# A change to a kernel

A Trainium2 kernel in raw Bass. Each change is traced through the code before it is run; then its result is given, and at the end why.

## The inputs

From the reference program:

~~~python
D_MODEL = 1024
BATCH = 1
SEQ = 512
DEPTH = 2
DEC_BATCH = 1
DEC_SEQ = 64
PAST_LEN = 512
CHUNK = 64
PLE_DIM = 256
HEAD_DIM = 64
NORM_EPS = 1e-6
NEG_BIG = -1e30
TINY = 1e-30
Q_BLOCK = 128
D_FF = 2816
MLA_HEADS = 6
MLA_Q_LORA = 256
MLA_KV_LORA = 128
MLA_NOPE = 64
MLA_ROPE = 32
MLA_V = 64
ROPE_BASE = 10000.0
SWA_HEADS = 6
SWA_KV_HEADS = 2
SWA_WINDOW = 128
SWA_WIN_CHUNKS = SWA_WINDOW // CHUNK
HG_HEADS = 4
HG_KEY = 64
HG_VAL = 64
MLA_IN = MLA_Q_LORA + MLA_KV_LORA + MLA_ROPE
SWA_IN = (SWA_HEADS + 2 * SWA_KV_HEADS) * HEAD_DIM
HG_IN = HG_HEADS * (2 * HG_KEY + 2 * HG_VAL)
D_IN = MLA_IN + SWA_IN + HG_IN
D_MIX = MLA_HEADS * MLA_V + SWA_HEADS * HEAD_DIM + HG_HEADS * HG_VAL
kernel_name = 'hybrid_mla_swa_hgrn2_streaming_step'
_drawn_inputs = setup_inputs
def setup_inputs(seed: int = 0) -> dict:
    key = jax.random.key(seed)
    ks = jax.random.split(key, 40)
    it = iter([ks[j] for j in range(40)])
    nrm = lambda shape, scale: jax.random.normal(next(it), shape, jnp.float32) * scale
    gain = lambda shape: 1.0 + 0.05 * jax.random.normal(next(it), shape, jnp.float32)
    return {
        'x_prompt': nrm((BATCH, SEQ, D_MODEL), 1.0),
        'x_sample': nrm((DEC_BATCH, DEC_SEQ, D_MODEL), 1.0),
        'p_prompt': nrm((DEPTH, BATCH, SEQ, PLE_DIM), 1.0),
        'p_sample': nrm((DEPTH, DEC_BATCH, DEC_SEQ, PLE_DIM), 1.0),
        'cache_mla_ckv': nrm((DEPTH, DEC_BATCH, PAST_LEN, MLA_KV_LORA), 1.0),
        'cache_mla_krope': nrm((DEPTH, DEC_BATCH, PAST_LEN, MLA_ROPE), 1.0),
        'cache_swa_k': nrm((DEPTH, DEC_BATCH, SWA_WINDOW, SWA_KV_HEADS, HEAD_DIM), 1.0),
        'cache_swa_v': nrm((DEPTH, DEC_BATCH, SWA_WINDOW, SWA_KV_HEADS, HEAD_DIM), 1.0),
        'state_hgrn': nrm((DEPTH, DEC_BATCH, HG_HEADS, HG_KEY, HG_VAL), 0.5),
        'ffn1_norm': gain((DEPTH, D_MODEL)),
        'ffn1_up': nrm((DEPTH, D_MODEL, 2 * D_FF), D_MODEL ** -0.5),
        'ffn1_down': nrm((DEPTH, D_FF, D_MODEL), D_FF ** -0.5),
        'mix_norm': gain((DEPTH, D_MODEL)),
        'w_in': nrm((DEPTH, D_MODEL, D_IN), D_MODEL ** -0.5),
        'mla_q_norm': gain((DEPTH, MLA_Q_LORA)),
        'mla_w_uq': nrm((DEPTH, MLA_Q_LORA, MLA_HEADS * (MLA_NOPE + MLA_ROPE)), MLA_Q_LORA ** -0.5),
        'mla_kv_norm': gain((DEPTH, MLA_KV_LORA)),
        'mla_w_ukv': nrm((DEPTH, MLA_KV_LORA, MLA_HEADS * (MLA_NOPE + MLA_V)), MLA_KV_LORA ** -0.5),
        'swa_sinks': nrm((DEPTH, SWA_HEADS), 0.5),
        'hg_lb_logits': nrm((DEPTH, HG_HEADS * HG_KEY), 0.5),
        'hg_out_norm': gain((DEPTH, HG_VAL)),
        'w_out': nrm((DEPTH, D_MIX, D_MODEL), D_MIX ** -0.5),
        'ffn2_norm': gain((DEPTH, D_MODEL)),
        'ffn2_up': nrm((DEPTH, D_MODEL, 2 * D_FF), D_MODEL ** -0.5),
        'ffn2_down': nrm((DEPTH, D_FF, D_MODEL), D_FF ** -0.5),
        'ple_norm': gain((DEPTH, D_MODEL)),
        'ple_gate': nrm((DEPTH, D_MODEL, D_MODEL), D_MODEL ** -0.5),
        'ple_proj': nrm((DEPTH, PLE_DIM, D_MODEL), PLE_DIM ** -0.5),
        'final_norm': gain((D_MODEL,)),
    }
def setup_inputs(seed=0):
    import zlib
    import numpy as np
    out = dict(_drawn_inputs(seed))
    spreads = {}
    factors = {'mla_q_norm': 8.0, 'swa_sinks': 8.0, 'hg_out_norm': 3.408, 'ple_norm': 4.861}
    for name, (base, spread) in spreads.items():
        noise = np.random.default_rng([zlib.crc32(name.encode()), seed]).standard_normal(out[name].shape)
        drawn = base * np.exp(spread * noise) if base else spread * noise
        out[name] = __import__('jax').numpy.asarray(drawn.astype(out[name].dtype))
    for name, factor in factors.items():
        out[name] = (out[name] * factor).astype(out[name].dtype)
    return out
~~~

## The kernel

This version passes the check below. Parts that the changes do not touch are left out, as marked.

~~~python
from contextlib import ExitStack
import numpy as np
import concourse.bass as bass
from concourse import mybir
F32 = mybir.dt.float32
F32R = mybir.dt.float32r
U8 = mybir.dt.uint8
ALU = mybir.AluOpType
ACT = mybir.ActivationFunctionType
AX = mybir.AxisListType
P = 128
DEPTH, D_MODEL, D_FF = 2, 1024, 2816
PROMPT, SAMPLE, PAST = 512, 64, 512
TOK = PROMPT + SAMPLE
HALF = TOK // 2
KD = D_MODEL // P
EPS, TINY = 1e-6, 1e-30
CHUNK_W = KD * P
FF_GROUPS = (8, 8, 6)
ROPE, NOPE = 32, 64
MLA_SCALE = (NOPE + ROPE) ** -0.5
SWA_SCALE = 64 ** -0.5
NEG = -1e30
FAR = 1e33
W_SLOTS, RAW_SLOTS, AHEAD = 4, 2, 3
# ... lines 26 to 42 left out
PAR = dict(mix=0, ffn2=8, ple=16, next=24, q_norm=32, kv_norm=34, hg_out=35, sink=36)
PAR_W = 42
# ... lines 45 to 54 left out
def plan():
    stored, items, uses, freed, raw = {}, {}, {}, [], {}
# ... lines 57 to 62 left out
        stored[name] = len(stored)
# ... lines 64 to 73 left out
        before = PARTS * PAIR_NO[f, g, q]
# ... lines 75 to 119 left out
DR, CH, US, FREED, RAW, AT_PLACE = plan()
N_DR, N_CH, N_PAIRS = len(DR), len(CH), len(PAIR_NO)
ITEM = {i: name for name, i in CH.items()}
PAD_US = -len(US) % 4
N_US = len(US) + PAD_US
# ... lines 125 to 163 left out
    def __init__(self, ctx, nc, name, per, seed=0):
        self.sem = ctx.enter_context(nc.semaphore(name))
        self.per, self.seed = per, seed
    def at(self, layer, count, more=0):
        return layer * self.per + (count + self.seed) + more
def hybrid_step(nc, x_t, p_t, w_all, uq, ukv, par_d, logits_d, cos_sin, ident_d, ones_d, head_ones_d, comb_d,
# ... lines 170 to 172 left out
    with ctx:
        base = -(-nc.sbuf_base // 64) * 64
        top = [base]
        def place(name, shape, dt=F32, at=None):
            size = int(np.prod(shape[1:])) * (1 if dt == U8 else 4)
            offset = top[0] if at is None else at
            if at is None:
                top[0] += -(-size // 32) * 32
            return nc.alloc_sbuf_tensor_at(name, shape, dt, offset=offset)
        T_BYTES = TOK * 4
        h = place("h", [P, KD, TOK])
        region = [top[0], top[0] + 2 * KD * T_BYTES]
        top[0] += 4 * KD * T_BYTES
        w_hi = place("w_hi", [P, W_SLOTS, CHUNK_W], F32R)
        w_lo = place("w_lo", [P, W_SLOTS, CHUNK_W], F32R)
# ... lines 188 to 190 left out
        par = place("par", [P, PAR_W])
# ... lines 192 to 199 left out
        eps = place("eps", [P, 1])
# ... lines 201 to 222 left out
        gate = place("gate", [P, 2, TOK], at=dense_at)
        val = place("val", [P, 2, TOK], at=dense_at + 2 * T_BYTES)
# ... lines 225 to 230 left out
        S = place("S", [P, 2, N_HG + 2, 64])
# ... lines 232 to 243 left out
        def arena(i):
# ... lines 245 to 257 left out
            m.kr = place(f"kr_{i}", [P, TOK], at=hid_at + T_BYTES)
            m.c_root = place(f"c_root_{i}", [P, TOK], at=hid_at + 2 * T_BYTES)
            m.A = place(f"A_{i}", [P, 2, N_HG, 64], at=hid_at + 3 * T_BYTES)
            m.swvT = place(f"swvT_{i}", [P, TOK], at=hid_at + 5 * T_BYTES)
            m.eG = place(f"eG_{i}", [P, 2, TOK], at=hid_at + 6 * T_BYTES)
            m.lv_q = m.eG
            m.qG = place(f"qG_{i}", [P, 2, TOK], at=hid_lo_at)
            m.fx = place(f"fx_{i}", [P, 2, TOK], at=hid_lo_at + 2 * T_BYTES)
            m.lv_e = place(f"lv_e_{i}", [P, 2, TOK], at=hid_lo_at + 2 * T_BYTES)
            m.vT = place(f"vT_{i}", [P, 2, TOK], at=hid_lo_at + 4 * T_BYTES)
            m.kdT = place(f"kdT_{i}", [P, 2, N_HG, 64], at=hid_lo_at + 4 * T_BYTES)
            m.kd = place(f"kd_{i}", [P, 2, TOK], at=hid_lo_at + 6 * T_BYTES)
# ... lines 270 to 272 left out
            def over(name, shape):
                t = place(name, shape, at=off[0])
                off[0] += -(-int(np.prod(shape[1:])) * 4 // 32) * 32
                assert off[0] <= xg_at + 2 * KD * T_BYTES
                return t
            m.kT = over(f"kT_{i}", [P, 2, PROMPT + PAST + SAMPLE])
            m.qT = over(f"qT_{i}", [P, 2, TOK])
            m.prob = over(f"prob_{i}", [P, 2, 2, 512])
            m.probT = over(f"probT_{i}", [P, 2, 2, 512])
            m.scaled_id = over(f"scaled_id_{i}", [P, 2, 2, P])
            m.stat = over(f"stat_{i}", [P, 2, 8])
# ... lines 284 to 292 stand in the diff
            return 2 * (u % (2 if beside_hgrn(u) else 4))
        def beside_hgrn(u):
            return US["ckv"] <= u <= US["swq2"]
        def hg_bank(name):
            return 6 - 2 * (STEPS.index(name) % 2)
        def hg_flat(name):
# ... lines 299 to 309 left out
        def ev(name, per, seed=0):
            return Event(ctx, nc, name, per, seed)
# ... lines 312 to 321 left out
        made = ev("made", N_US, 8)
# ... lines 323 to 332 left out
        inverted = ev("inverted", 4)
        passed = ev("passed", 0)
        const_in = ev("const_in", 0)
        gain_in = ev("gain_in", 0)
        x_in = [ev(f"x_in{t}", 0) for t in range(KD)]
        x_sq = ev("x_sq", 0)
# ... lines 339 to 344 stand in the diff
        last_sq = ev("last_sq", 0)
        last_sum = ev("last_sum", 0)
        last_root = ev("last_root", 0)
        last_inv = ev("last_inv", 0)
        lb_step = ev("lb_step", 0)
        lb_exp = ev("lb_exp", 0)
# ... lines 351 to 405 left out
        h_emb = ev("h_emb", 8)
        y_done = ev("y_done", 0)
        token_half = (slice(0, HALF), slice(HALF, TOK))
        stored = ev("stored", 16 * 10)
# ... lines 410 to 472 left out
        def _(sp):
            m = arenas[0]
            def load(layer, name, wait=True):
                place, no = RAW[name]
                if no > 1 or layer:
                    sp.wait_ge(wlo_ready.sem, wlo_ready.at(layer - (no == 1), BEFORE[name] + 1))
                sp.dma_start(raw_home(name), w_all[layer * N_DR + DR[name]]).then_inc(raw_in[place].sem, 16)
            load(0, ORDER[0])
            for t in range(1, KD, 2):
                sp.dma_start(h[:, t, :], x_t[:, t, :]).then_inc(x_in[t].sem, 16)
            load(0, ORDER[1])
            for dst, src in ((ones[:, :], ones_d), (cs[:, :], cos_sin), (ident[:, :], ident_d),
                             (head_ones[:, :], head_ones_d), (comb[:, :, :], comb_d), (dist[:, :], dist_d),
                             (diag[:, :], diag_d), (lbl[:, :, :], logits_d)):
                sp.dma_start(dst, src).then_inc(const_in.sem, 16)
            for L, m in enumerate(arenas):
                inputs = DR["ffn1.2.up6"]
                for name in ORDER[0 if L else RAW_SLOTS:inputs]:
                    if name == "ffn1.0.down2":
                        sp.wait_ge(made.sem, made.at(L, US["ffn1.0.up8"] + 1))
                    load(L, name)
                sp.wait_ge(made.sem, made.at(L, US["ffn1.2.up0"] + 1))
                if L == 0:
                    sp.dma_start(mask_f[:, :, :], mask_d).then_inc(mask_in.sem, 16)
                sp.dma_start(par[:, :], par_d[L]).then_inc(layer_in.sem, 16)
                sp.dma_start(uq_w[:, :, :, :], uq[L]).then_inc(layer_in.sem, 16)
                sp.dma_start(ckv[:, PROMPT:PROMPT + PAST], ckv_c[L]).then_inc(layer_in.sem, 16)
                sp.dma_start(swk[:, PROMPT:PROMPT + 128], swk_c[L]).then_inc(layer_in.sem, 16)
                sp.dma_start(swv[:, 4, :], swv_c[L]).then_inc(layer_in.sem, 16)
                sp.dma_start(S[:, :, S_SAMPLE, :], hg_s[L]).then_inc(layer_in.sem, 16)
# ... lines 503 to 505 left out
                sp.wait_ge(made.sem, made.at(L, US["swq2"] + 1))
                for a in range(2):
                    sp.dma_start(m.kT[64:96, a, PROMPT:PROMPT + PAST], krope_c[L]).then_inc(late_in.sem, 16)
                sp.dma_start(m.kT[96:100, :, :], late_k_d).then_inc(late_in.sem, 16)
                sp.dma_start(m.qT[96:100, :, :], late_q_d).then_inc(late_in.sem, 16)
                sp.dma_start(m.ukv_w[:, :, :], ukv[L]).then_inc(late_in.sem, 16)
                sp.wait_ge(c_norm.sem, c_norm.at(L, 5))
                sp.dma_start(ckv_o[L, :, 0:PROMPT], ckv[:, 0:PROMPT]).then_inc(stored.sem, 16)
                sp.dma_start(ckv_o[L, :, PROMPT:TOK], ckv[:, PROMPT + PAST:]).then_inc(stored.sem, 16)
                sp.dma_start(krope_o[L], krs[64:96, :]).then_inc(stored.sem, 16)
                sp.wait_ge(drained.sem, drained.at(L, US["swq2"] + 1))
                sp.dma_start(swk_o[L, 0], swk[:, PROMPT - 128:PROMPT]).then_inc(stored.sem, 16)
                sp.dma_start(swk_o[L, 1], swk[:, PROMPT + 64:]).then_inc(stored.sem, 16)
                sp.dma_start(swv_o[L, 0], swv[:, 3, :]).then_inc(stored.sem, 16)
                sp.dma_start(swv_o[L, 1, 0:64], swv[64:128, 4, :]).then_inc(stored.sem, 16)
                sp.dma_start(swv_o[L, 1, 64:128], swv[0:64, 5, :]).then_inc(stored.sem, 16)
                sp.wait_ge(S_ready.sem, S_ready.at(L, S_ready.per))
                sp.dma_start(hg_o[L, 0], S[:, :, N_HG - 2, :]).then_inc(stored.sem, 16)
                sp.dma_start(hg_o[L, 1], S[:, :, S_SAMPLE + 1, :]).then_inc(stored.sem, 16)
                sp.wait_ge(stored.sem, stored.at(L, stored.per))
                by_itself(sp)
                for name in ORDER[n_mix:]:
                    if name == "ffn2.2.up6":
# ... lines 529 to 539 stand in the diff
            act.dma_start(par[:, :], par_d[DEPTH]).then_inc(gain_in.sem, 16)
            for t in range(0, KD, 2):
                act.dma_start(h[:, t, :], x_t[:, t, :]).then_inc(x_in[t].sem, 16)
            act.wait_ge(zeroed.sem, 1)
            act.activation(first_use[:, :], zero[:, 0:1], ACT.Copy)
            def split_hi(layer, n):
                s, name = n % W_SLOTS, ITEM[n]
# ... lines 547 to 556 left out
                if n >= W_SLOTS or layer:
                    signal, count = FREED[(n - W_SLOTS) % N_CH]
                    signal = made if signal == "made" else part_made
                    act.wait_ge(signal.sem, signal.at(layer - (n < W_SLOTS), count))
                if at is None:
                    act.activation(w_hi[:, s, :], raw_home(name), ACT.Copy).then_inc(whi_ready.sem, 1)
                else:
                    count = len(ITEM_PARTS[i])
                    act.activation(item_slot(w_hi, n, count), item_raw(q, i), ACT.Copy).then_inc(whi_ready.sem, 1)
# ... lines 566 to 570 left out
            def root(layer, use, scale, out, k):
                act.wait_ge(made.sem, made.at(layer, US[use] + 1))
# ... lines 573 to 585 left out
            for t in range(KD):
                act.activation(sq8[:, t, :], h[:, t, :], ACT.Square).then_inc(x_sq.sem, 1)
# ... lines 588 to 590 left out
            def ffn(L, f):
                for g, pairs in enumerate(FF_GROUPS):
# ... lines 593 to 601 left out
                    for t in range(pairs):
# ... lines 603 to 615 left out
                        if not split:
                            act.activation(m.hid_hi[:, t, :], val[:, b, :], ACT.Copy).then_inc(hidhi_ready.sem, 1)
# ... lines 618 to 623 left out
                        if f == "ffn2" and g == 2 and t == 3:
                            act.wait_ge(p_in.sem, p_in.at(L, 16))
                            act.activation(p_hi[:, :, :], p_raw[:, :, :], ACT.Copy).then_inc(p_split.sem, 1)
# ... lines 627 to 634 left out
                    for t in range(KD):
                        step(L, CH[f"{f}.{g}.down{t}"])
                        act.wait_ge(drained.sem, drained.at(L, US[f"{f}.{g}.down{t}"] + 1))
                        if f == "ffn1" and t == 0:
                            act.wait_ge(layer_in.sem, layer_in.at(L, layer_in.per))
                        xg_split(t, PAR["mix"] if f == "ffn1" else PAR["ple"], m)
            def mixer_inputs(L):
                for name in W_IN:
# ... lines 643 to 645 left out
                    if name == "q0":
                        act.wait_ge(drained.sem, drained.at(L, US["f1"] + 1))
                        act.activation(m.fx[:, :, :], m.fx[:, :, :], ACT.Exp, scale=-1.0).then_inc(f_exp.sem, 1)
# ... lines 649 to 653 left out
                    if name == "i1":
                        act.wait_ge(G_ready.sem, G_ready.at(L, G_ready.per))
# ... lines 656 to 716 left out
            def softmax_exp(L, u):
# ... lines 718 to 723 left out
                for a in range(1 if v == 4 else 2):
                    if kind == "swa":
                        ins = act.activation(m.prob[:, b, a, 0:nk + 1], score[:, b, a, 0:nk + 1], ACT.Exp,
                                             bias=m.stat[:, b, 2 + a:3 + a], scale=SWA_SCALE,
# ... lines 728 to 730 left out
                    elif v < 4:
                        act.activation(m.prob[:, b, a, 0:nk], s_pair(x)[:, a, 0:nk], ACT.Exp,
                                       bias=m.stat[:, b, 2 + a:3 + a], scale=MLA_SCALE,
                                       accum_out=m.stat[:, b, 4 + a:5 + a]).then_inc(s_free[x % 2].sem, 1)
                    else:
                        act.activation(flat[:, 0:nk], s_flat(x)[:, 0:nk], ACT.Exp, bias=m.stat[:, b, 2:3],
                                       scale=MLA_SCALE, accum_out=m.stat[:, b, 4:5]).then_inc(s_free[x % 2].sem, 2)
# ... lines 738 to 749 left out
            def outputs(L, pair, part):
                cols = out_cols[part]
                act.wait_ge(pv_done.sem, pv_done.at(L, VARIANTS * pair + 4 + part))
                act.activation(m.out_raw[:, out_tile(pair), cols], out_flat[:, cols], ACT.Copy).then_inc(out_copied.sem, 1)
# ... lines 754 to 756 left out
            def attention(L):
# ... lines 758 to 762 left out
                for u in range(UNITS):
                    if u + 1 < UNITS:
                        copy_t(L, u + 1)
                    if u == MEAN_SQUARES:
                        for j in range(2):
                            x = X["M", j]
                            made_wait(act, L, x)
                            act.activation(halves(m.tmp[:, j, :]), s_pair(x)[:, :, 0:HALF], ACT.Sqrt,
                                           bias=eps[:, 0:1]).then_inc(s_free[x % 2].sem, 2)
# ... lines 772 to 779 left out
                    if u == 0:
                        act.wait_ge(O_out.sem, O_out.at(L, 4))
                        act.activation(m.tmp[:, 0:2, :], hk[:, :, :], ACT.Square).then_inc(O_sq.sem, 1)
                    if u == HEAD_HI:
                        act.wait_ge(O_norm.sem, O_norm.at(L, 6))
                        act.activation(m.hid_hi[:, 6:8, :], hk[:, :, :], ACT.Copy).then_inc(O_hi.sem, 1)
                outputs(L, PAIRS - 1, 1)
            for L, m in enumerate(arenas):
# ... lines 788 to 792 left out
                for t in range(KD):
                    step(L, CH[f"out{t}"])
                    act.wait_ge(drained.sem, drained.at(L, US[f"out{t}"] + 1))
                    xg_split(t, PAR["ffn2"], m)
                ffn(L, "ffn2")
                follows = L + 1 < DEPTH
                def handed_on(t):
                    act.wait_ge(h_emb.sem, h_emb.at(L, t + 1))
                    xg_split(t, PAR["next"], arenas[L + 1])
                for half in range(2):
                    step(L, CH[f"proj{half}"])
                    for t in range(4 * half, 4 * half + 4):
                        step(L, CH[f"gate{t}"])
                        if t == 0:
# ... lines 807 to 812 stand in the diff
                        act.activation(gate[:, t % 2, :], gate[:, t % 2, :], ACT.Sigmoid) \
# ... lines 814 to 826 stand in the diff
            dve.memset(eps[:, :], EPS).then_inc(drained.sem, 4)
            dve.memset(sink8[:, :], 0.0)
            dve.memset(lb[:, :], 0.0)
            dve.memset(zero[:, :], 0.0).then_inc(zeroed.sem, 1)
            def split_lo(layer, n):
                s, at = n % W_SLOTS, pair_item(ITEM[n])
                dve.wait_ge(whi_ready.sem, whi_ready.at(layer, n + 1))
                if at is None:
                    dve.tensor_tensor(w_lo[:, s, :], raw_home(ITEM[n]), w_hi[:, s, :].bitcast(F32),
                                      ALU.subtract).then_inc(wlo_ready.sem, 1)
                else:
                    _, _, q, i = at
                    count = len(ITEM_PARTS[i])
                    dve.tensor_tensor(item_slot(w_lo, n, count), item_raw(q, i),
                                      item_slot(w_hi, n, count).bitcast(F32), ALU.subtract).then_inc(wlo_ready.sem, 1)
            def step(layer, n):
                if n + AHEAD < N_CH:
                    split_lo(layer, n + AHEAD)
                elif layer + 1 < DEPTH:
                    split_lo(layer + 1, n + AHEAD - N_CH)
            def inverse(layer, use, roots, out, early=None):
                dve.wait_ge(root_done.sem, root_done.at(layer, roots))
                if early is None:
                    dve.reciprocal(out, out).then_inc(drained.sem, 1)
                    dve.wait_ge(drained.sem, drained.at(layer, US[use] + 1))
                else:
                    dve.reciprocal(out, out).then_inc(inverted.sem, 1)
                    dve.wait_ge(inverted.sem, inverted.at(layer, early))
            def scaled(layer, u, out, more=0):
                dve.wait_ge(made.sem, made.at(layer, u + 1, more * 4))
# ... lines 857 to 879 left out
            def limits():
# ... lines 881 to 890 left out
                dve.reciprocal(lbt[:, 3, :], lbt[:, 3, :]).then_inc(lb_step.sem, 1)
                dve.wait_ge(lb_step.sem, 5)
                dve.tensor_tensor(lbt[:, 1, :], lbt[:, 1, :], lbt[:, 3, :], ALU.mult).then_inc(lb_step.sem, 1)
                dve.tensor_tensor(lbt[:, 2, :], lbt[:, 2, :], lbt[:, 3, :], ALU.mult).then_inc(lb_step.sem, 1)
# ... lines 895 to 899 left out
            def add_product(L, f, g, q, j):
# ... lines 901 to 907 left out
                else:
                    dve.wait_ge(made.sem, made.at(L, v0 + 2 * q + 2))
# ... lines 910 to 920 left out
            def ffn(L, f):
                roots = 1 if f == "ffn1" else 5
                for g, pairs in enumerate(FF_GROUPS):
# ... lines 924 to 933 left out
                    for t in range(pairs):
# ... lines 935 to 954 left out
                        dve.tensor_tensor(to, halves(gated[:, b, :]), to, ALU.mult).then_inc(prod_done.sem, 1)
# ... lines 956 to 990 left out
                    for t in range(KD):
                        u = US[f"{f}.{g}.down{t}"]
                        step(L, CH[f"{f}.{g}.down{t}"])
                        dve.wait_ge(made.sem, made.at(L, u + 1))
                        dve.scalar_tensor_tensor(halves(h[:, t, :]), slot(u), 0.5, halves(h[:, t, :]),
                                                 ALU.mult, ALU.add).then_inc(drained.sem, 1)
# ... lines 997 to 1155 left out
            def products(L, n):
# ... lines 1157 to 1167 left out
                dve.tensor_tensor(part(m.lv_q[:, n % 2, :], True), part(hq[:, j, :], True), part(e, True),
                                  ALU.mult).then_inc(lv_qk.sem, 1)
                dve.tensor_tensor(part(m.lv_k[:, n % 2, :], False), part(hk[:, j, :], False), part(e, False),
                                  ALU.mult).then_inc(lv_qk.sem, 1)
# ... lines 1172 to 1191 left out
            def head_norm(L, u):
                flat = lambda t: t.rearrange("p a n -> p (a n)")
                if u in HEAD_NORM[0:4]:
# ... lines 1195 to 1197 left out
                    dve.reciprocal(part, part).then_inc(O_norm.sem, 1)
                if u == HEAD_NORM[4]:
                    dve.wait_ge(O_norm.sem, O_norm.at(L, 4))
                    dve.scalar_tensor_tensor(flat(hk[:, :, :]), flat(hk[:, :, :]),
                                             par[:, PAR["hg_out"]:PAR["hg_out"] + 1], flat(m.tmp[:, :, :]),
                                             ALU.mult, ALU.mult).then_inc(O_norm.sem, 1)
                if u == HEAD_NORM[5]:
                    dve.wait_ge(O_norm.sem, O_norm.at(L, 5))
                    dve.tensor_tensor(hk[:, :, :], hk[:, :, :], hg[:, :, :], ALU.mult).then_inc(O_norm.sem, 1)
# ... lines 1207 to 1224 left out
            def bias(L, u):
# ... lines 1226 to 1228 left out
                for a in range(2):
# ... lines 1230 to 1240 left out
                    dve.scalar_tensor_tensor(score[rows, b, at, 0:nk], dist[rows, k0:k0 + nk],
                                             -slope / SWA_SCALE, s_pair(x)[rows, a, 0:nk],
                                             ALU.mult, ALU.add).then_inc(s_free[x % 2].sem, 1)
            def bound(L, u):
# ... lines 1245 to 1255 left out
                dve.tensor_scalar(m.stat[:, b, 2:2 + n], m.stat[:, b, 0:n], -SWA_SCALE if kind == "swa" else -MLA_SCALE,
                                  None, ALU.mult).then_inc(bound_done.sem, 1)
            def invert(L, u):
# ... lines 1259 to 1262 left out
                dve.reciprocal(m.stat[:, b, 6:6 + n], m.stat[:, b, 4:4 + n]).then_inc(recip_done.sem, 1)
            def outputs(L, pair, part):
                cols = out_cols[part]
# ... lines 1266 to 1292 left out
            for L, m in enumerate(arenas):
# ... lines 1294 to 1298 left out
                for t in range(KD):
                    step(L, CH[f"out{t}"])
                    u = US[f"out{t}"]
                    dve.wait_ge(made.sem, made.at(L, u + 1))
                    dve.tensor_tensor(halves(h[:, t, :]), slot(u), halves(h[:, t, :]), ALU.add) \
                       .then_inc(drained.sem, 1)
                    if t:
                        xg_rest(L, t - 1, xhi_ready.at(L, 8 + t), PAR["ffn2"], m)
                xg_rest(L, KD - 1, xhi_ready.at(L, 16), PAR["ffn2"], m)
                ffn(L, "ffn2")
                follows = L + 1 < DEPTH
                for half in range(2):
                    step(L, CH[f"proj{half}"])
                    for t in range(4):
                        u = US[f"proj{half}.{t}"]
                        dve.wait_ge(made.sem, made.at(L, u + 1))
                        dve.tensor_copy(halves(pp[:, t, :]), slot(u)).then_inc(drained.sem, 1)
                    for t in range(4 * half, 4 * half + 4):
                        step(L, CH[f"gate{t}"])
                        u = US[f"gate{t}"]
                        if t == 0:
                            inverse(L, "ple.norm", 6, r[:, :], 4)
                        if t == KD - 1 and not follows:
                            continue
                        last = 1 if t == 0 else PAD_US if t == KD - 1 else 0
                        scaled(L, u, halves(gate[:, t % 2, :])).then_inc(drained.sem, 1 + last)
                        if t and follows:
                            xg_rest(L, t - 1, xhi_ready.at(L, 24 + t), PAR["next"], arenas[L + 1])
                        dve.wait_ge(sig_done.sem, sig_done.at(L, t + 1))
                        dve.tensor_tensor(val[:, t % 2, :], gate[:, t % 2, :], pp[:, t % 4, :], ALU.mult) \
                           .then_inc(emb_mul.sem, 1)
                        dve.wait_ge(emb_mul.sem, emb_mul.at(L, t + 1))
                        dve.tensor_tensor(h[:, t, :], h[:, t, :], val[:, t % 2, :], ALU.add) \
                           .then_inc(h_emb.sem, 1)
# ... lines 1333 to 1357 stand in the diff
            def square(t, sq_count, acc_count):
                if t == 0:
                    pool.tensor_tensor(acc[:, :], h[:, 0, :], h[:, 0, :], ALU.mult).then_inc(acc_done.sem, 1)
                    return
                pool.wait_ge(acc_done.sem, acc_count)
                pool.tensor_tensor(sq[:, :], h[:, t, :], h[:, t, :], ALU.mult).then_inc(sq_done.sem, 1)
                pool.wait_ge(sq_done.sem, sq_count)
                pool.tensor_tensor(acc[:, :], acc[:, :], sq[:, :], ALU.add).then_inc(acc_done.sem, 1)
            def squares(L, set_no, wait, norm, count=KD):
                for t in range(count):
                    wait(t)
                    if t == 0:
                        pool.wait_ge(made.sem, made.at(L, US[norm] + 1))
                    square(t, sq_done.at(L, 7 * set_no + t), acc_done.at(L, 8 * set_no + t))
            def scale_identity(L, u):
# ... lines 1373 to 1380 left out
                pool.tensor_tensor(m.scaled_id[:, b, 0:n, :], ident[:, :].unsqueeze(1).to_broadcast([P, n, P]),
                                   m.stat[:, b, 6:6 + n].unsqueeze(2).to_broadcast([P, n, P]), ALU.mult) \
                    .then_inc(id_ready.sem, 1)
            def combine_weights(L, f, g, q):
# ... lines 1385 to 1391 left out
                for no, (to, x, y, op, i) in enumerate(steps):
                    if q:
                        pool.wait_ge(wlo_ready.sem, wlo_ready.at(L, CH[f"{f}.{g}.pair{q - 1}.{i}"] + 1))
# ... lines 1395 to 1397 left out
            def combine_hidden(L, f, g, t):
# ... lines 1399 to 1406 left out
                pool.tensor_tensor(part(T3), keep[:, k, HALF:TOK], second, ALU.subtract).then_inc(t_done.sem, 1)
                pool.wait_ge(t_done.sem, t_done.at(L, done + 1))
                pool.tensor_tensor(part(T2), keep[:, k, 0:HALF], part(T3), ALU.subtract).then_inc(t_done.sem, 1)
# ... lines 1410 to 1419 left out
            for L, m in enumerate(arenas):
# ... lines 1421 to 1423 left out
                pool.wait_ge(made.sem, made.at(L, US["mix.norm"] + 1))
                pool.wait_ge(drained.sem, drained.at(L, US["ckv"] + 1))
                for lo, hi, to in ((0, PROMPT, 0), (PROMPT, TOK, PROMPT + PAST)):
                    c = ckv[:, to:to + hi - lo]
                    pool.tensor_tensor(acc[:, lo:hi], c, c, ALU.mult).then_inc(c_sq.sem, 1)
                for j, dst in enumerate((sq, m.cq1_sq)):
                    pool.wait_ge(drained.sem, drained.at(L, US[f"cq{j}"] + 1))
                    pool.tensor_tensor(dst[:, :], cq[:, j, :], cq[:, j, :], ALU.mult).then_inc(c_sq.sem, 1)
# ... lines 1432 to 1436 left out
                        .then_inc(k_placed.sem, 1)
                for u in range(UNITS):
                    scale_identity(L, u)
                squares(L, 1, lambda t: pool.wait_ge(drained.sem, drained.at(L, US[f"out{t}"] + 1)), "cq.norm")
                ffn(L, "ffn2")
                squares(L, 2, lambda t: pool.wait_ge(drained.sem, drained.at(L, US[f"ffn2.2.down{t}"] + 1)),
# ... lines 1443 to 1448 stand in the diff
            pe.sem_inc(made.sem, made.seed)
            pe.wait_ge(zeroed.sem, 1)
            for _ in range(WARM):
                pe.matmul(ps[0:64, 7, 0:64], zero[:, :], zero[:, :], start=True, stop=True)
            for parity in range(2):
                pe.sem_inc(s_free[parity].sem, 2)
# ... lines 1455 to 1460 left out
            def dense(n, u, src_hi, src_lo, kts, w_at=lambda k: k * P, wait=None):
                s = n % W_SLOTS
                for k in kts:
                    if wait is not None:
                        wait(k)
                    wh, wl = (w[:, s, w_at(k):w_at(k) + P] for w in (w_hi, w_lo))
                    for i, (w, m) in enumerate(((wh, src_hi), (wh, src_lo), (wl, src_hi))):
                        for c in range(2):
                            ins = pe.matmul(ps[:, bank(u) + c, 0:HALF], w, m[:, k, c * HALF:(c + 1) * HALF],
                                            start=(k == kts[0] and i == 0), stop=(k == kts[-1] and i == 2))
                return ins
            def down_pair(L, f, g, q):
                grp, v0 = split_group(f, g), US[f"{f}.{g}.down0"]
                n = CH[f"{f}.{g}.pair{q}.0"]
                for j, (_, item, weight, op, _) in enumerate(PRODUCTS):
                    i, s = OPS * q + j, (n + item) % W_SLOTS
# ... lines 1477 to 1483 left out
                    for k in range(4):
                        if q == 0:
                            pe.wait_ge(ops_ready.sem, ops_ready.at(L, ready_at + 2 * k))
                        wh, wl = (w[:, s, off + P * k:off + P * k + P] for w in (w_hi, w_lo))
                        for e, (w, x) in enumerate(((wh, m.ops_hi), (wh, ops_lo), (wl, m.ops_hi))):
                            ins = pe.matmul(ps[:, product_bank(v0, i), 0:HALF], w, x[:, op, k, :],
                                            start=(k == 0 and e == 0), stop=(k == 3 and e == 2))
# ... lines 1491 to 1496 stand in the diff
                if layer == 0 and use == "ffn1.norm":
                    pe.wait_ge(const_in.sem, 16 * 8)
                pe.wait_ge(acc_done.sem, acc_count)
                for c in range(2):
                    ins = pe.matmul(ps[:, bank(u) + c, 0:HALF], ones[:, :], acc[:, c * HALF:(c + 1) * HALF],
                                    start=True, stop=True)
                ins.then_inc(made.sem, 1)
# ... lines 1504 to 1506 left out
            def ffn(L, f):
                set_no = 0 if f == "ffn1" else 2
                for g, pairs in enumerate(FF_GROUPS):
                    c0, u0 = CH[f"{f}.{g}.up0"], US[f"{f}.{g}.up0"]
                    def four(i, c, u, first):
                        for q in range(4):
# ... lines 1513 to 1515 left out
                            dense(c + q, uq_, m.xg_hi, m.xg_lo, KT, wait=wait).then_inc(made.sem, 1)
# ... lines 1517 to 1530 left out
                    with pe.Fori(0, KD // 4) as i:
                        for q in range(4):
# ... lines 1533 to 1536 left out
                            dense(d0 + q, v0 + q, m.hid_hi, m.hid_lo, tuple(range(pairs)), wait=wait) \
                                .then_inc(made.sem, 1)
            def mixer_inputs(L):
                for name in W_IN:
# ... lines 1541 to 1547 left out
                    dense(n, u, m.xg_hi, m.xg_lo, KT, wait=wait).then_inc(made.sem, 1)
# ... lines 1549 to 1552 left out
                    if name == "swk":
# ... lines 1554 to 1559 left out
                        ins.then_inc(made.sem, 1)
                    if name == "swv":
                        small_sum(L, "cq.norm", [sq[:, :], m.cq1_sq[:, :]], ones[:, :], c_sq.at(L, 4))
                    if name == "g0":
# ... lines 1564 to 1567 left out
                        turn_blocks(m.swvT[:, :], bank(u)).then_inc(made.sem, 1)
# ... lines 1569 to 1575 left out
            def small_sum(L, use, srcs, lhs, count):
# ... lines 1577 to 1583 left out
                ins.then_inc(made.sem, 1)
# ... lines 1585 to 1619 left out
            def level(L, n, b0):
# ... lines 1621 to 1626 left out
                if n < 2:
                    pe.wait_ge(S_ready.sem, S_ready.at(L, S_ready.per))
# ... lines 1629 to 1680 left out
            def project(L, pr):
                if pr == 0:
                    pe.wait_ge(k_placed.sem, k_placed.at(L, 2))
                    pe.wait_ge(late_in.sem, late_in.at(L, late_in.per))
# ... lines 1685 to 1794 left out
            for L, m in enumerate(arenas):
# ... lines 1796 to 1806 left out
                for t in range(KD):
                    ready(L, CH[f"out{t}"], US[f"out{t}"])
                    dense(CH[f"out{t}"], US[f"out{t}"], m.hid_hi, m.hid_lo, mixed,
                          wait=split if t == 0 else None).then_inc(made.sem, 1)
                ffn(L, "ffn2")
                pe.wait_ge(p_ready.sem, p_ready.at(L, 1))
                for half in range(2):
                    n = CH[f"proj{half}"]
                    for t in range(4):
                        u = US[f"proj{half}.{t}"]
                        ready(L, n, u)
                        dense(n, u, p_hi, p_lo, (0, 1), lambda k, t=t: (2 * t + k) * P).then_inc(made.sem, 1)
                    for t in range(4 * half, 4 * half + 4):
# ... lines 1820 to 1825 stand in the diff
                            norm(L, "ple.norm", L * 32 + 32)
            L, b0 = DEPTH - 1, bank(SUM_SLOT)
            pe.wait_ge(drained.sem, drained.at(L, SUM_SLOT + 1))
            pe.wait_ge(acc_done.sem, acc_done.at(L, 8 * 3 + KD - 1))
            for c, cols in enumerate(token_half):
                pe.matmul(ps[:, b0 + c, 0:HALF], ones[:, :], acc[:, cols], start=True, stop=False)
            for c, cols in enumerate(token_half):
                pe.wait_ge(last_sq.sem, c + 1)
                pe.matmul(ps[:, b0 + c, 0:HALF], ones[:, :], val[:, 0, cols], start=False, stop=True) \
# ... lines 1835 to 1837 left out
def _weights(a):
    out = np.zeros((DEPTH * N_DR, P, CHUNK_W), np.float32)
    for i in range(DEPTH):
        def put(name, block):
            out[i * N_DR + DR[name], :, :block.shape[1]] = block
        for f in ("ffn1", "ffn2"):
            up, down = a[f + "_up"][i], a[f + "_down"][i]
            j = 0
            for g, pairs in enumerate(FF_GROUPS):
# ... lines 1847 to 1861 left out
        cols = {"ckv": w[:, 256:384], "kr": np.concatenate([kr, swapped, kr, swapped], axis=1),
# ... lines 1863 to 1915 left out
def kernel(**inputs):
# ... lines 1917 to 1920 left out
        both = np.concatenate([prompt, sample], axis=0).T
        return both.reshape(-1, P, TOK).transpose(1, 0, 2)
    par = np.zeros((DEPTH + 1, P, PAR_W), np.float32)
# ... lines 1924 to 1976 left out
~~~

## The check

Each version is built for the chip and then run in the instruction-level simulator with its race detector on. The run must end, and the outputs must be finite and agree with the reference within bounds. A version can fail by a data race, a semaphore race, a deadlock, NaN or inf, wrong values, a read of memory that it has not written, or a refusal by the build. The simulator fills memory that was never written with NaN and refuses most reads of bytes that still belong to an earlier tile. The race detector takes semaphore waits and drains, with what follows from them, as order. Queue order serves between TensorE's matmuls and transposes, except in the row-tile case below; on another engine it does not order a compute instruction's write after an earlier compute instruction's read, whatever the distance. It also counts as data races, when nothing orders them, two engines on one PSUM bank and 32-partition quadrant, reads included; two matmuls from different row tiles of one tiling mode into one bank and quadrant; and two Pool instructions in which different Q7 cores both read or both write the same 16 partitions, the cores being counted from each operand's start partition. A wait on an engine's compute instruction covers its earlier compute instructions. Most reads of SBUF or PSUM bytes last written under another tensor's name are refused, padding included.

## Change 1, to the kernel above

~~~diff
--- before.py
+++ after.py
@@ -284,9 +284,12 @@
             m.ukv_w = over(f"ukv_w_{i}", [P, 3, 256])
             return m
         arenas = [arena(i) for i in range(DEPTH)]
+        hg_gain = place("hg_gain", [P, 4, TOK], at=region[0] + KD * T_BYTES)
         sq8 = place("sq8", [P, KD, TOK], at=region[1] + KD * T_BYTES)
         ps = ctx.enter_context(nc.psum_tensor("ps", [P, 8, 512], F32))
         SUM_SLOT = US["gate5"]
+        ROOT_SLOT = US["gate6"]
+        POOL_TILES = (4, 2)
         def slot(u):
             return ps[:, bank(u):bank(u) + 2, 0:HALF]
         def bank(u):
@@ -339,6 +342,10 @@
         zeroed = ev("zeroed", 0)
         x_add = ev("x_add", 0)
         last_gate = ev("last_gate", 0)
+        first_half = ev("first_half", 0)
+        last_r = ev("last_r", 0)
+        gained = ev("gained", 0)
+        y_pool = ev("y_pool", 0)
         last_sig = ev("last_sig", 0)
         last_mul = ev("last_mul", 0)
         last_h = ev("last_h", 0)
@@ -529,11 +536,15 @@
                         sp.wait_ge(made.sem, made.at(L, US["ffn2.2.up0"] + 1))
                         sp.dma_start(p_raw[:, :, :], p_t[L]).then_inc(p_in.sem, 16)
                     load(L, name)
-            for c in range(2):
-                for t in range(KD):
-                    sp.wait_ge(y_done.sem, KD * c + t + 1)
-                    sp.dma_start(y_t[:, t, token_half[c]], m.y[:, t, token_half[c]]).then_inc(stored.sem, 16)
-            sp.wait_ge(stored.sem, DEPTH * stored.per + 16 * 2 * KD)
+            for c, mine in enumerate(POOL_TILES):
+                made_y = sum(KD - n for n in POOL_TILES[:c])
+                for t in range(mine, KD, 2):
+                    sp.wait_ge(y_done.sem, made_y + t - mine + 2)
+                    sp.dma_start(y_t[:, t:t + 2, token_half[c]], m.y[:, t:t + 2, token_half[c]]).then_inc(stored.sem, 16)
+                for t in range(0, mine, 2):
+                    sp.wait_ge(y_pool.sem, sum(POOL_TILES[:c]) + t + 2)
+                    sp.dma_start(y_t[:, t:t + 2, token_half[c]], m.y[:, t:t + 2, token_half[c]]).then_inc(stored.sem, 16)
+            sp.wait_ge(stored.sem, DEPTH * stored.per + 16 * KD)
         @block.scalar
         def _(act):
             m = arenas[0]
@@ -807,6 +818,10 @@
                             root(L, "ple.norm", 1.0, r[:, :], 0)
                         if t and follows:
                             handed_on(t - 1)
+                        if 0 < t <= 4 and not follows:
+                            act.wait_ge(h_emb.sem, h_emb.at(L, t))
+                            act.activation(hg_gain[:, t - 1, :], h[:, t - 1, :], ACT.Copy,
+                                           scale=par[:, PAR["next"] + t - 1:PAR["next"] + t]).then_inc(gained.sem, 1)
                         if t == KD - 1 and not follows:
                             continue
                         act.wait_ge(drained.sem, drained.at(L, US[f"gate{t}"] + 1))
@@ -814,13 +829,27 @@
                            .then_inc(sig_done.sem, 1)
                 if follows:
                     handed_on(KD - 1)
-            for c, cols in enumerate(token_half):
+            def last_sigmoid(c):
                 act.wait_ge(last_gate.sem, c + 1)
-                act.activation(gate[:, 1, cols], gate[:, 1, cols], ACT.Sigmoid).then_inc(last_sig.sem, 1)
-            for c, cols in enumerate(token_half):
+                act.activation(gate[:, 1, token_half[c]], gate[:, 1, token_half[c]], ACT.Sigmoid).then_inc(last_sig.sem, 1)
+            def last_square(c):
+                act.wait_ge(last_h.sem, c + 1)
+                act.activation(val[:, 0, token_half[c]], h[:, KD - 1, token_half[c]], ACT.Square).then_inc(last_sq.sem, 1)
+            def last_sqrt(c):
                 act.wait_ge(last_sum.sem, c + 1)
-                act.activation(r[:, cols], slot(SUM_SLOT)[:, c, :], ACT.Sqrt, bias=eps[:, 0:1]) \
+                act.activation(r[:, token_half[c]], slot(SUM_SLOT)[:, c, :], ACT.Sqrt, bias=eps[:, 0:1]) \
                    .then_inc(last_root.sem, 1)
+            def last_copy(c):
+                act.wait_ge(last_inv.sem, c + 1)
+                act.activation(r[:, token_half[c]], slot(ROOT_SLOT)[:, c, :], ACT.Copy).then_inc(last_r.sem, 1)
+            last_sigmoid(0)
+            last_square(0)
+            last_sigmoid(1)
+            last_sqrt(0)
+            last_square(1)
+            last_sqrt(1)
+            last_copy(0)
+            last_copy(1)
         @block.vector
         def _(dve):
             m = arenas[0]
@@ -1333,25 +1362,25 @@
                 if follows:
                     xg_rest(L, KD - 1, xhi_ready.at(L, 32), PAR["next"], arenas[L + 1])
             t, u = KD - 1, US[f"gate{KD - 1}"]
-            dve.wait_ge(made.sem, made.at(DEPTH - 1, u + 1))
             for c, cols in enumerate(token_half):
+                if c == 0:
+                    dve.wait_ge(first_half.sem, 1)
+                else:
+                    dve.wait_ge(made.sem, made.at(DEPTH - 1, u + 1))
                 dve.tensor_tensor(gate[:, 1, cols], slot(u)[:, c, :], r[:, cols], ALU.mult).then_inc(last_gate.sem, 1)
-            for c, cols in enumerate(token_half):
                 dve.wait_ge(last_sig.sem, c + 1)
                 dve.tensor_tensor(val[:, 1, cols], gate[:, 1, cols], pp[:, t % 4, cols], ALU.mult) \
                    .then_inc(last_mul.sem, 1)
                 dve.wait_ge(last_mul.sem, c + 1)
                 dve.tensor_tensor(h[:, t, cols], h[:, t, cols], val[:, 1, cols], ALU.add).then_inc(last_h.sem, 1)
-                dve.wait_ge(last_h.sem, c + 1)
-                dve.tensor_tensor(val[:, 0, cols], h[:, t, cols], h[:, t, cols], ALU.mult).then_inc(last_sq.sem, 1)
             for c, cols in enumerate(token_half):
                 dve.wait_ge(last_root.sem, c + 1)
-                dve.reciprocal(r[:, cols], r[:, cols]).then_inc(last_inv.sem, 1)
+                dve.reciprocal(slot(ROOT_SLOT)[:, c, :], r[:, cols]).then_inc(last_inv.sem, 1)
                 dve.wait_ge(last_inv.sem, c + 1)
-                for t in range(KD):
+                for t in range(POOL_TILES[c], KD):
                     dve.scalar_tensor_tensor(m.y[:, t, cols], h[:, t, cols],
                                              par[:, PAR["next"] + t:PAR["next"] + t + 1],
-                                             r[:, cols], ALU.mult, ALU.mult).then_inc(y_done.sem, 1)
+                                             slot(ROOT_SLOT)[:, c, :], ALU.mult, ALU.mult).then_inc(y_done.sem, 1)
         @block.gpsimd
         def _(pool):
             m = arenas[0]
@@ -1443,6 +1472,11 @@
                         "ffn2.norm")
                 squares(L, 3, lambda t: pool.wait_ge(h_emb.sem, h_emb.at(L, t + 1)), "ple.norm",
                         KD if L + 1 < DEPTH else KD - 1)
+            pool.wait_ge(gained.sem, 4)
+            for c, cols in enumerate(token_half):
+                pool.wait_ge(last_r.sem, c + 1)
+                for t in range(POOL_TILES[c]):
+                    pool.tensor_tensor(m.y[:, t, cols], hg_gain[:, t, cols], r[:, cols], ALU.mult).then_inc(y_pool.sem, 1)
         @block.tensor
         def _(pe):
             m = arenas[0]
@@ -1491,6 +1525,17 @@
                     if j < PARTS:
                         ins.then_inc(part_made.sem, 1)
                 ins.then_inc(made.sem, 2)
+            def by_token_half(n, u):
+                s = n % W_SLOTS
+                for c in range(2):
+                    for k in range(KD):
+                        wh, wl = (w[:, s, k * P:k * P + P] for w in (w_hi, w_lo))
+                        for i, (w, x) in enumerate(((wh, m.xg_hi), (wh, m.xg_lo), (wl, m.xg_hi))):
+                            ins = pe.matmul(ps[:, bank(u) + c, 0:HALF], w, x[:, k, c * HALF:(c + 1) * HALF],
+                                            start=(k == 0 and i == 0), stop=(k == KD - 1 and i == 2))
+                    if c == 0:
+                        ins.then_inc(first_half.sem, 1)
+                ins.then_inc(made.sem, 1 + PAD_US)
             def norm(layer, use, acc_count):
                 u = US[use]
                 free(layer, u)
@@ -1820,6 +1865,9 @@
                         u = US[f"gate{t}"]
                         ready(L, CH[f"gate{t}"], u)
                         last = PAD_US if t == KD - 1 else 0
+                        if t == KD - 1 and L == DEPTH - 1:
+                            by_token_half(CH[f"gate{t}"], u)
+                            continue
                         dense(CH[f"gate{t}"], u, m.xg_hi, m.xg_lo, KT,
                               wait=xg_wait(L * 32 + 25) if t == 0 else None).then_inc(made.sem, 1 + last)
                         if t == 0:
~~~

### Trace

1. The hunks in order.
 - `hg_gain` [P,4,TOK] F32 is placed at `region[0] + KD * T_BYTES`. `ROOT_SLOT = US["gate6"]` and `POOL_TILES = (4, 2)` are new.
 - New events: `first_half`, `last_r`, `gained`, `y_pool`.
 - SP stores y in tile pairs, counting on `y_done` and `y_pool`.
 - ACT makes `hg_gain` for tiles 0..3 in the last layer.
 - The ACT tail is reordered, gains the squares, and gains copies from `slot(ROOT_SLOT)` to `r`.
 - The DVE tail gates by half, writes its reciprocal to PSUM, and computes y for the remaining tiles.
 - Pool computes y for tiles 0..3 in half 0 and tiles 0..1 in half 1.
 - PE adds `by_token_half` for the last gate.

2. SP counts. For c=0, mine=4, made_y=0, so t=4,6 wait for `y_done` 2,4 and t=0,2 wait for `y_pool` 2,4. For c=1, mine=2, made_y=8-4=4, so t=2,4,6 wait for 6,8,10 and t=0 waits for `y_pool` 4+0+2=6. DVE makes 4+6=10 increments and Pool makes 4+2=6. The stores number 4+4=8=KD, each adding 16, which matches `16 * KD`. The stores cover all 8 tiles in both halves.

3. `hg_gain` writes. At t=1..4 ACT waits `h_emb.at(L, t)` and writes tile t-1, giving four `gained` increments; Pool waits for 4. Could this wait close a cycle? Tile t-1 needs `sig_done` for t-1, which ACT issued in its previous trip, and the gate product, which PE makes without ACT's later work. At t=4 ACT has already done `step(L, CH["proj1"])` and `step` for gate4. No cycle appears. The scale operand `par[:, PAR["next"] + t - 1]` is a [P,1] SBUF pointer with the final norm gain, the same columns DVE uses for y.

4. `hg_gain` bytes. It takes tiles 8..11 of region 0. The placement of `m.xg_*`, `hid_at` and `m.y` is in left-out lines. The hand-over writes arena L+1's xg, and the second arena has its hidden tiles in the other region if the regions alternate; then these bytes were hidden-low tiles, whose PE readers precede gate0, and `h_emb` follows gate0's `made`. The printed lines show no conflict here, though the left-out lines decide it.

5. `by_token_half`. For c=0 it runs 8 × 3 = 24 matmuls into `bank(u)`, start only at k=0,i=0, stop at k=7,i=2, then `first_half` +1. For c=1 it does the same in `bank(u)+1`, then `made` +1+PAD_US, the same total as before. DVE reads bank `bank(u)` after `first_half >= 1` while PE writes `bank(u)+1`. Those are separate banks, so no bank conflict arises there.

6. The last gate on DVE and ACT. c=0: gate product, `last_gate` 1, sigmoid, `last_sig` 1, product with `pp`, `last_mul` 1, add to h, `last_h` 1. ACT then squares into `val[:, 0, cols]`; the earlier DVE readers of `val[:, 0]` are covered by `last_h`. Next ACT takes `last_sigmoid(1)`, which needs `last_gate` 2, a DVE instruction not needing ACT's later ones. `last_sqrt(0)` follows PE's sum at `last_sq` 1. Values 1 then 2 are met in order, so no hang shows.

7. `r` reuse. ACT's sqrt for half c writes `r[:, cols]` after `last_sum` c+1, which follows `last_h` c+1, which follows DVE's gate read. DVE's reciprocal reads it after `last_root` c+1. ACT's `last_copy(c)` rewrites it after `last_inv` c+1. Pool reads it after `last_r` c+1. The order is closed for r.

8. `ROOT_SLOT` ownership. gate6 lies one slot after `SUM_SLOT` and one before gate7; with four slots of two banks the three are distinct. No PE product comes after gate7 except the sums in gate5's slot. DVE's own read of gate6 is covered by its later wait on `emb_mul`, so the reciprocal write is ordered after it. The write is fp32 to PSUM by DVE, and the y instruction has one tensor operand in PSUM, which is legal.

9. Who reads `slot(ROOT_SLOT)[:, c, :]` after the reciprocal? DVE: `dve.wait_ge(last_inv.sem, c + 1)`, then for c=0 four `scalar_tensor_tensor` with `slot(ROOT_SLOT)[:, 0, :]` as operand. ACT: `act.wait_ge(last_inv.sem, c + 1)`, then `act.activation(r[...], slot(ROOT_SLOT)[:, c, :], ACT.Copy)`. Both are released by the same increment. Is one ordered against the other? DVE never waits for `last_r`; only Pool does. ACT never waits for `y_done`; only SP does. For c=0, ACT also passes `last_sqrt(1)` first, but that waits on `last_sum` 2, which depends on PE and ACT's square, not on DVE's y instructions.

10. The same question for c=1. DVE issues six y instructions for tiles 2..7 from bank `bank(ROOT_SLOT)+1`, and ACT's `last_copy(1)` reads that bank after `last_inv` 2. DVE's wait for `last_root` 2 precedes the reciprocal and says nothing of ACT's later copy. Again no edge in either direction.

11. Whether two reads matter. The Trainium skill's PSUM page states that ScalarE and VectorE on one bank and quadrant at once raise `PSUM_COLLISION`, reads against reads included, and that the hardware does not arbitrate. Both operands span all 128 partitions of one bank, so every quadrant is shared. The check counts this as a data race, and the simulated values would not matter.

12. The ACT copy(0) against the DVE write for c=1: these use banks +0 and +1, so they do not meet. Pool touches only SBUF, with operands on the same partitions per core. No other fault is established.

13. Weighing. Counts, r ordering and the split gate close. The unordered ACT and DVE reads of the `ROOT_SLOT` bank do not close and exist on every schedule, since no wait joins them. The forecast is a data race of the PSUM-bank kind.

Verdict before the run: it fails with a data race (chance of passing: 5 in 100).

### Result

The version failed with a data race.

~~~text
PsumBankConflict: PSUM bank conflict (core 0): Activation READ(ps) and the earlier DVE READ(ps) both use PSUM bank 6, partitions 0-31, and nothing orders them: the earlier instruction is DVE instruction #1983 and engine Activation is only synchronized with DVE instructions through #1979.
Prior Instruction I-7974 : DVE TensorScalarPtr out=[dt.float32@y_1_154_set+4032:[[4608, 128], [1, 288]]] in=[dt.float32@h_49_set+4032:[[4608, 128], [1, 288]], dt.float32@par_55_set+31:[[42, 128], [1, 1]], dt.float32@ps_set+3072:[[4096, 128], [1, 288]]] op0=AluOpType.mult reverse0=False op1=AluOpType.mult reverse1=False apply_transpose=False is_tensor_scalar_addr=False is_scalar_tensor_tensor=True is_tensor_tensor_scan=False negate_second_output=False  update:S[y_done]++1
Current Instruction I-3844 : ACT Activation wait:S[last_inv]>=1 out=[dt.float32@r_52_set:[[576, 128], [1, 288]]] in=[dt.float32@ps_set+3072:[[4096, 128], [1, 288]], 0, 1, 0] func=ActivationFunctionType.Copy  update:S[last_r]++1
~~~

## Trying a fix

Steps 9 and 10 already found this fault. Bank 6 is `slot(ROOT_SLOT)[:, 0, :]`: #1983 is DVE's tile-7 y instruction (par+31), and #1979 is the reciprocal that `last_inv` counts. ACT's I-3844 copy reads there unordered. Making DVE wait for `last_r` orders the readers in both halves.

~~~diff
--- before.py
+++ after.py
@@ -1378,4 +1378,5 @@
                 dve.reciprocal(slot(ROOT_SLOT)[:, c, :], r[:, cols]).then_inc(last_inv.sem, 1)
                 dve.wait_ge(last_inv.sem, c + 1)
+                dve.wait_ge(last_r.sem, c + 1)
                 for t in range(POOL_TILES[c], KD):
                     dve.scalar_tensor_tensor(m.y[:, t, cols], h[:, t, cols],
~~~

DVE now reads each root bank only after ACT's copy of it completes, while the copy still follows the reciprocal. ACT's copy for half 0 also sits behind `last_sqrt(1)`, but that needs `last_sq` 2 and `last_h` 2, both available before DVE's second loop, so no cycle arises. No count changes. What remains is a fault hidden behind this one, in Pool's y writes or the stores, where the placement of `m.y` is not printed. Chance of passing: 88 in 100.

The patched version passed the check.

The run confirms that ordering DVE's y reads after ACT's copies cures the fault; the patched version was not run on a chip. DVE's y instructions for half 0 now start only after `last_sqrt(1)` and `last_copy(0)`. One forecast clause is wrong: "both available before DVE's second loop". `last_sq` 2 comes from ACT's `last_square(1)`, which nothing orders before that loop; it needs nothing from the loop, so no cycle forms.

## Why change 1 failed

The rule comes from the check text: two engines on one PSUM bank and 32-partition quadrant need an order, reads included. The Trainium skill's PSUM page agrees. Before the change the reciprocal stayed in `r`, in SBUF, so no second engine read a root bank.

On a chip (not run), the PSUM page measures `PSUM_COLLISION` and wrong data for ScalarE and VectorE reads that overlap. The shared release makes overlap likely, so this is real harm.

The trace in hindsight. The forecast was right. Steps 9 and 10 decided it and hold: ACT's copy and DVE's y instructions are released by the same `last_inv` increment, with no wait between them. Step 11 supplied the rule that two reads count.

Step 4 rested on left-out placements and on a guess that the regions alternate. The patched version keeps `hg_gain`, the paired stores, the `POOL_TILES` split and `by_token_half`, so those raise no objection from the check; that settles nothing about the chip. Step 8's slot spacing rested on unprinted step numbers; the message confirms only bank 6 for the root slot's first half.

To carry over. When a change parks a value in PSUM for one engine and lets another copy it out, check that the two engines' reads of that bank and quadrant are ordered against each other, not only each against the write.
